# A change to a kernel

A Trainium2 kernel in Tile. Each change is traced through the code before it is run; then its result is given, and at the end why.

## The inputs

From the reference program:

~~~python
D_MODEL = 1024
BATCH = 1
SEQ = 1024
DEPTH = 1
DEC_BATCH = 8
DEC_SEQ = 16
PAST_LEN = 256
CHUNK = 64
D_MIX = D_MODEL
D_ATT = D_MIX // 2
HEAD_DIM = 64
N_HEADS = D_ATT // HEAD_DIM
D_CONV = D_MIX - D_ATT
CONV_WIDTH = 31
CONV_STATE = CONV_WIDTH - 1
D_FF = 2816
Q_BLOCK = 128
N_MOD = 9
EPS = 1e-6
D_IN = 3 * D_ATT + N_HEADS + 2 * D_CONV
kernel_name = "fox_conformer_hybrid_stream_step"
_first_inputs = setup_inputs
_narrow_inputs = setup_inputs
~~~

The reference program's inputs, by name, type and shape:

~~~text
x_prompt: float32 [1, 1024, 1024]
x_sample: float32 [8, 16, 1024]
c_prompt: float32 [1, 1024]
c_sample: float32 [8, 1024]
cache_k: float32 [1, 8, 256, 8, 64]
cache_v: float32 [1, 8, 256, 8, 64]
cache_logf: float32 [1, 8, 256, 8]
state_conv: float32 [1, 8, 30, 512]
w_ada: float32 [1, 1024, 9216]
b_ada: float32 [1, 9216]
g_ffn1: float32 [1, 1024]
w_up1: float32 [1, 1024, 5632]
w_down1: float32 [1, 2816, 1024]
g_mix: float32 [1, 1024]
w_in: float32 [1, 1024, 2568]
b_f: float32 [1, 8]
g_q: float32 [1, 64]
g_k: float32 [1, 64]
conv_w: float32 [1, 31, 512]
conv_b: float32 [1, 512]
conv_ln_g: float32 [1, 512]
conv_ln_b: float32 [1, 512]
w_out: float32 [1, 1024, 1024]
g_ffn2: float32 [1, 1024]
w_up2: float32 [1, 1024, 5632]
w_down2: float32 [1, 2816, 1024]
g_final: float32 [1, 1024]
~~~

## The kernel

This version passes the check below. Parts that the changes do not touch are left out, as marked.

~~~python
from contextlib import ExitStack
import concourse.bass as bass
import concourse.tile as tile
from concourse import mybir
from concourse._compat import with_exitstack
from concourse.masks import make_identity
F32 = mybir.dt.float32
F32R = mybir.dt.float32r
BF16 = mybir.dt.bfloat16
AF = mybir.ActivationFunctionType
ALU = mybir.AluOpType
AX = mybir.AxisListType
PSUM = bass.MemoryType.PSUM
DRAM = bass.MemoryType.DRAM
P = 128
D = 1024
KD = D // P
SEQ = 1024
NS = 8
TS = 16
NTOK = SEQ + NS * TS
C = 384
NC3 = NTOK // C
DFF = 2816
NF = DFF // P
H = 8
DH = 64
DA = H * DH
DC = 512
CW = 31
ST = CW - 1
PAST = 256
LK = PAST + TS
EPS = 1e-6
NEG = -1e30
U_OFF = 3 * DA + H
WSL = 4 * 264
@with_exitstack
def trunk_layer(
# ... lines 40 to 42 left out
    w_ada, b_ada, g_ffn1, w_up1, w_down1, g_mix, w_in, b_f, g_q, g_k,
    conv_w, conv_b, conv_ln_g, conv_ln_b, w_out, g_ffn2, w_up2, w_down2, g_final,
    y_prompt, y_sample, k_prompt, v_prompt, f_prompt, s_prompt,
    k_sample, v_sample, f_sample, s_sample,
):
    nc = tc.nc
    pe, act, dve, pool_e, sp = nc.tensor, nc.scalar, nc.vector, nc.gpsimd, nc.sync
    def open_pool(name, side, bufs=1, **kw):
        m = tc.tile_pool(name=name, bufs=bufs, side=side, reuse_waits="tile", **kw)
        return m, m.__enter__()
    def close_pool(m):
        m.__exit__(None, None, None)
    const = ctx.enter_context(tc.tile_pool(name="const", bufs=1, side="left"))
    xp = ctx.enter_context(tc.tile_pool(name="xp", bufs=1, side="left"))
    tp = ctx.enter_context(tc.tile_pool(name="tp", bufs=4, side="left"))
    dram = ctx.enter_context(tc.tile_pool(name="dram", bufs=1, space=DRAM))
    def tmp(n, name="tmp", p=P):
        t = tp.tile([P, 768], F32, tag="tmp", name=name)
        return t[:p, :n]
    def r32(ap):
        return ap.bitcast(F32)
    pending = []
    def defer(n, f):
        pending.append([n, f])
    def tick():
        for e in pending:
            e[0] -= 1
        due = [e for e in pending if e[0] <= 0]
        for e in due:
            pending.remove(e)
        for _, f in due:
            f()
    def flush():
        while pending:
            tick()
    class Stream:
        def __init__(self, blocks):
            self.blocks, self.raw, self.hl = blocks, {}, {}
            self.nd = self.ns = 0
            self.sub = pool_e
        def dma(self, n):
            while self.nd < min(n, self.limit):
                src, a, b = self.blocks[self.nd]
                t = self.rawp.tile([P, WSL], F32, tag="raw", name="raw", bufs=3)
                v = t[:, :a * b].rearrange("p (a b) -> p a b", b=b)
                sp.dma_start(v, src)
                self.raw[self.nd] = t[:, :a * b]
                self.nd += 1
        def split(self, n):
            while self.ns < min(n, self.limit):
                self.dma(self.ns + 1)
                _, a, b = self.blocks[self.ns]
                raw = self.raw.pop(self.ns)
                hi = self.pool.tile([P, WSL], F32R, tag="wh", name="wh", bufs=4)
                lo = self.pool.tile([P, WSL], F32R, tag="wl", name="wl", bufs=4)
                act.copy(hi[:, :a * b], raw)
                self.sub.tensor_sub(lo[:, :a * b], raw, r32(hi[:, :a * b]))
                self.hl[self.ns] = tuple(
                    t[:, :a * b].rearrange("p (a b) -> p a b", b=b) for t in (hi, lo)
                )
                self.ns += 1
                self.dma(self.ns + 3)
        def take(self, i):
            self.split(i + 1)
            return self.hl.pop(i)
    def kpn(ap):
        return ap.rearrange("(k p) n -> p k n", p=P)
    def ffn_units():
        u = [("U", 0), ("U", 1)]
        for g in range(NF // 2):
            if 2 * g + 2 < NF:
                u.append(("U", 2 * g + 2))
            u.append(("D", g))
            if 2 * g + 3 < NF:
                u.append(("U", 2 * g + 3))
        return u
    def ffn_blocks(wu, wd):
        out = []
        for kind, i in ffn_units():
            if kind == "U":
                out.append((kpn(wu[:, i * P:(i + 1) * P]), KD, P))
                out.append((kpn(wu[:, DFF + i * P:DFF + (i + 1) * P]), KD, P))
            else:
                for f in (2 * i, 2 * i + 1):
                    out.append((wd[f * P:(f + 1) * P, :].unsqueeze(1), 1, D))
        return out
    QKV = [(1280, 264), (1024, 256), (512, 256), (768, 256), (0, 256), (256, 256)]
    blocks = ffn_blocks(w_up1, w_down1)
    b_u = len(blocks)
    for ct in range(4):
        for half in range(2):
            o = U_OFF + half * DC + ct * P
            blocks.append((kpn(w_in[:, o:o + P]), KD, P))
    b_qkv = len(blocks)
    for c0, n in QKV:
        for kq in range(2):
            blocks.append((kpn(w_in[kq * 512:(kq + 1) * 512, c0:c0 + n]), 4, n))
    b_out = len(blocks)
    for half in range(2):
        for n in range(4):
            blocks.append((kpn(w_out[half * 512:(half + 1) * 512, n * 256:(n + 1) * 256]), 4, 256))
    b_f2 = len(blocks)
    blocks += ffn_blocks(w_up2, w_down2)
    ws = Stream(blocks)
    ident = const.tile([P, P], F32, name="ident")
    identb = const.tile([P, P], BF16, name="identb")
    ones = const.tile([P, P], F32, name="ones")
    onesr = const.tile([P, P], F32R, name="onesr")
    maskd = const.tile([P, P], BF16, name="maskd")
    eps = const.tile([P, 1], F32, name="eps")
    vecs = const.tile([P, 108], F32, name="vecs")
    cw = const.tile([P, 4, CW], F32, name="cw")
    gqc = const.tile([P, 1], F32, name="gqc")
    gkb = const.tile([P, DH], F32, name="gkb")
    bfb = const.tile([P, H], F32, name="bfb")
    mods = const.tile([P, 72, 9], F32, name="mods")
    amod = const.tile([P, 3, KD, 9], F32, name="amod")
    hgate = const.tile([P, 2, KD, 9], F32, name="hgate")
    xt = [xp.tile([P, KD, C], F32, name=f"x{c}") for c in range(NC3)]
    bada = vecs[:, 0:72]
    gnorm = [vecs[:, 72 + 8 * i:80 + 8 * i] for i in range(3)]
    convb, lng, lnb = (vecs[:, 96 + 4 * i:100 + 4 * i] for i in range(3))
    qd = dram.tile([SEQ, DA], F32, name="qd")
    kd = dram.tile([SEQ, DA], F32, name="kd")
    vd = dram.tile([NTOK, DA], F32, name="vd")
    nfd = dram.tile([H, SEQ], F32, name="nfd")
    nfsd = dram.tile([H, NS, LK], F32, name="nfsd")
    mps, ps = open_pool("ps", "left", space=PSUM)
    nb = 7
    def bank(name="b"):
        return ps.tile([P, 512], F32, tag="b", name=name, bufs=nb)
    man = tc.manual_schedule(engines={mybir.EngineType.PE})
    man.__enter__()
    mraw, ws.rawp = open_pool("raw", "left")
    mw, wp = open_pool("w1", "left")
    ws.pool, ws.limit = wp, b_out
    mh, hp = open_pool("h1", "left")
    ma, adp = open_pool("ada", "right")
    mpro, pro = open_pool("pro", "right")
    cst32 = adp.tile([P, KD, 32], F32, tag="cst32", name="cst32")
    xrows = [x_prompt[0, i * P:(i + 1) * P, :] for i in range(8)] + [x_sample.rearrange("s t d -> (s t) d")]
    cwide = pro.tile([9, D], F32, tag="cw", name="cwide")
    vrow = pro.tile([80, P], F32, tag="vrow", name="vrow")
    vrow2 = adp.tile([28, P], F32, tag="vrow2", name="vrow2")
    xin = {}
    def load_x(i):
        xin[i] = pro.tile([P, D], F32, tag="xin", name="xin", bufs=6)
        sp.dma_start(xin[i], xrows[i])
    def load_small():
        for i, v in enumerate((g_mix, g_ffn2)):
            sp.dma_start(vrow2[8 * i:8 + 8 * i, :], v[0].rearrange("(r p) -> r p", p=P))
        for i, v in enumerate((conv_b, conv_ln_g, conv_ln_b)):
            sp.dma_start(vrow2[16 + 4 * i:20 + 4 * i, :], v[0].rearrange("(r p) -> r p", p=P))
        for j in range(2):
            sp.dma_start(gqc[j * DH:(j + 1) * DH, :], g_q.rearrange("o d -> d o"))
        sp.dma_start(gkb, g_k.to_broadcast([P, DH]))
        sp.dma_start(bfb, b_f.to_broadcast([P, H]))
    sp.dma_start(cwide[0:1, :], c_prompt)
    sp.dma_start(cwide[1:9, :], c_sample)
    for i in range(3):
        load_x(i)
    sp.dma_start(vrow[0:72, :], b_ada[0].rearrange("(r p) -> r p", p=P))
    sp.dma_start(vrow[72:80, :], g_ffn1[0].rearrange("(r p) -> r p", p=P))
    make_identity(nc, ident)
    dve.memset(ones, 1.0)
    dve.tensor_copy(onesr, ones)
    dve.memset(eps, EPS)
    dve.tensor_copy(identb, ident)
    pool_e.memset(maskd, 0.0)
    pool_e.affine_select(out=maskd, in_=maskd, pattern=[[-1, P]], compare_op=ALU.is_ge, fill=NEG, base=0, channel_multiplier=1)
    def T(out, in_):
        pe.transpose(out, in_, ident[:in_.shape[0], :in_.shape[0]])
    act.activation(cwide, cwide, AF.Silu)
    pc = bank("pc")
    for k in range(KD):
        T(pc[:, k * 9:(k + 1) * 9], cwide[:, k * P:(k + 1) * P])
    pcv = pc[:, :72].rearrange("p (k s) -> p k s", s=9)
    dve.memset(cst32, 0.0)
    dve.tensor_copy(cst32[:, :, 0:9], pcv)
    def place_vec():
        pv = bank("pv")
        T(pv[:, :80], vrow)
        act.copy(vecs[:, :80], pv[:, :80])
    def place_small():
        pv = bank("pv")
        T(pv[:, :28], vrow2)
        act.copy(vecs[:, 80:], pv[:, :28])
        dve.tensor_scalar(gqc, gqc, DH ** -0.5, None, ALU.mult)
    def place_x(i, t):
        c, o = divmod(i, 3)
        for hf in range(2):
            b = bank("xb")
            for k in range(4):
                T(b[:, k * P:(k + 1) * P], t[:, (hf * 4 + k) * P:(hf * 4 + k + 1) * P])
            dst = xt[c][:, hf * 4:hf * 4 + 4, o * P:(o + 1) * P]
            src = b.rearrange("p (k t) -> p k t", t=P)
            if hf or c:
                act.copy(dst, src)
            else:
                dve.tensor_copy(dst, src)
    SETS = [[2, 0], [3, 1], [4, 5]] + [list(range(j, j + 4)) for j in range(6, 18, 4)]
    KORD = [6, 7, 0, 1, 2, 3, 4, 5]
    STEPS = [(s, k) for s in range(len(SETS)) for k in KORD]
    def finish_mod(j):
        m, ks = j // 2, slice(4 * (j % 2), 4 * (j % 2) + 4)
        sl = mods[:, 4 * j:4 * j + 4, :]
        if m in (1, 4, 7):
            i = m // 3
            dve.scalar_tensor_tensor(
                amod[:, i, ks], sl, 1.0, gnorm[i][:, ks].unsqueeze(2).to_broadcast([P, 4, 9]), ALU.add, ALU.mult)
        elif m in (2, 8):
            dve.tensor_scalar(hgate[:, m // 8, ks], sl, 0.5, None, ALU.mult)
    ada_raw = {}
    def ada_load(n):
        if n >= len(STEPS) or n in ada_raw:
            return
        g, k = STEPS[n]
        js = SETS[g]
        t = adp.tile([P, 2048], F32, tag="araw", name="araw", bufs=2)
        rows = w_ada[0, k * P:(k + 1) * P]
        if js == list(range(js[0], js[0] + len(js))):
            sp.dma_start(t[:, :512 * len(js)], rows[:, 512 * js[0]:512 * (js[-1] + 1)])
        else:
            for i, j in enumerate(js):
                sp.dma_start(t[:, 512 * i:512 * (i + 1)], rows[:, 512 * j:512 * (j + 1)])
        ada_raw[n] = [t[:, 512 * i:512 * (i + 1)] for i in range(len(js))]
    def ada_bulk(g, tags):
        for n in range(g * KD, g * KD + 2):
            ada_load(n)
        ts = []
        for j, tag in zip(SETS[g], tags):
            ts.append(hp.tile([P, 6, 512], F32, tag=tag, name="abulk"))
        for k in range(0, 6, 2):
            for j, t in zip(SETS[g], ts):
                sp.dma_start(t[:, k:k + 2], kpn(w_ada[0, k * P:(k + 2) * P, j * 512:(j + 1) * 512]))
        for k in range(6):
            ada_raw[g * KD + 2 + k] = [t[:, k] for t in ts]
    ada_n, ada_p, ada_ev = [0], [None], []
    def ada_mm():
        n = ada_n[0]
        ada_n[0] += 1
        g, k = STEPS[n]
        js = SETS[g]
        first, last = n % KD == 0, n % KD == KD - 1
        if first:
            ada_p[0] = ps.tile([P, 512], F32, tag="pa", name="pa", bufs=1)
        pa = ada_p[0]
        for i, raw in enumerate(ada_raw.pop(n)):
            pe.matmul(pa[32 * i:32 * i + 32, :], lhsT=cst32[:, k, :], rhs=raw, start=first, stop=last)
        if n >= 2 * KD - 2:
            ada_load(n + 2)
        if last:
            ev = tmp(512, "ev", 32 * len(js))
            act.copy(ev, pa[:32 * len(js), :])
            ada_ev.append((js, ev))
    def ada_tail():
        js, ev = ada_ev.pop(0)
        r = 32 * len(js)
        pt = bank("pt")
        for i in range(4):
            T(pt[:, i * r:(i + 1) * r], ev[:, i * P:(i + 1) * P])
        for i, j in enumerate(js):
            ptv = pt[:, :4 * r].rearrange("p (i s) -> p i s", s=r)[:, :, 32 * i:32 * i + 9]
            dve.tensor_tensor(
                mods[:, 4 * j:4 * j + 4, :], ptv, bada[:, 4 * j:4 * j + 4].unsqueeze(2).to_broadcast([P, 4, 9]),
                ALU.add)
            finish_mod(j)
    def ada_group():
        for _ in range(KD):
            ada_mm()
    def run(gen, n):
        for _ in range(n):
            if next(gen, "end") == "end":
                return False
        return True
    hh, hl = {}, {}
    rstd = {}
    ssq = {}
    def stats_a(c):
        x = xt[c]
        acc = tmp(768, "acc").rearrange("p (k t) -> p k t", t=C)
        act.activation(acc, x[:, 0:2, :], AF.Square)
        for kk in range(1, 4):
            sq = tmp(768, "sq").rearrange("p (k t) -> p k t", t=C)
            act.activation(sq, x[:, 2 * kk:2 * kk + 2, :], AF.Square)
            dve.tensor_tensor(acc, acc, sq, ALU.add)
        s1 = tmp(C, "s1")
        dve.tensor_tensor(s1, acc[:, 0], acc[:, 1], ALU.add)
        ssq[c] = s1
    rdiag = {}
    def stats_b(c):
        b = bank("nb")
        s1 = ssq.pop(c)
        for o in range(3):
            pe.matmul(b[:, o:o + 1], lhsT=s1[:, o * P:(o + 1) * P], rhs=ones[:, 0:1], start=True, stop=True)
        r3 = tp.tile([P, 4], F32, tag="r3", name="r3", bufs=2)[:, :3]
        act.activation(r3, b[:, :3], AF.Sqrt, scale=1.0 / D, bias=eps)
        dve.reciprocal(r3, r3)
        rh = tp.tile([P, C], F32R, tag="rstd", name="rh", bufs=2)
        rl = tp.tile([P, C], F32R, tag="rstd", name="rl", bufs=2)
        for o in range(3):
            sl = slice(o * P, (o + 1) * P)
            act.activation(rh[:, sl], ident, AF.Copy, scale=r3[:, o:o + 1])
            dve.scalar_tensor_tensor(rl[:, sl], ident, r3[:, o:o + 1], r32(rh[:, sl]), ALU.mult, ALU.subtract)
        rdiag[c] = rh, rl
    def stats_c(c):
        b = bank("rb")
        rh, rl = rdiag.pop(c)
        pe.matmul(b[:, :C], lhsT=onesr, rhs=rh, start=True, stop=False)
        pe.matmul(b[:, :C], lhsT=onesr, rhs=rl, start=False, stop=True)
        rstd[c] = b[:, :C]
    def norm_apply(c, i, part=range(4)):
        A = amod[:, i]
        S = mods[:, (3 * i) * 8:(3 * i + 1) * 8, :]
        x, r = xt[c], rstd[c]
        if 0 in part:
            hh[c] = hp.tile([P, KD, C], F32R, tag=f"hh{c}", name=f"hh{c}")
            hl[c] = hp.tile([P, KD, C], F32R, tag=f"hl{c}", name=f"hl{c}")
        n = C if c < 2 else 256
        for k2 in part:
# ... lines 363 to 369 left out
            if c == 2 and k2 % 2:
# ... lines 371 to 379 left out
                dve.tensor_sub(hl[c][:, ks, n:], tk, r32(hh[c][:, ks, n:]))
    def mm3(out, wk, mv, first, last):
        (wh, wl), (mh_, ml_) = wk, mv
        pe.matmul(out, lhsT=wh, rhs=mh_, start=first, stop=False)
        pe.matmul(out, lhsT=wh, rhs=ml_, start=False, stop=False)
        pe.matmul(out, lhsT=wl, rhs=mh_, start=False, stop=last)
    def residual(c, dt, b, gate):
        xs = xt[c][:, dt, :]
        n = C if c < 2 else 256
        dve.scalar_tensor_tensor(xs[:, :n], b[:, :n], gate[:, dt, 0:1], xs[:, :n], ALU.mult, ALU.add)
        if c == 2:
            t = tmp(P, "rs")
            dve.tensor_tensor(
                t.rearrange("p (s t) -> p s t", t=TS), b[:, 256:C].rearrange("p (s t) -> p s t", t=TS),
                gate[:, dt, 1:9].unsqueeze(2).to_broadcast([P, NS, TS]), ALU.mult)
            dve.tensor_tensor(xs[:, 256:], xs[:, 256:], t, ALU.add)
    def glu_mm(c, w0, w1):
        pa, pb = bank("ua"), bank("ub")
        for b, (wh, wl) in ((pa, w0), (pb, w1)):
            for k in range(KD):
                mm3(b[:, :C], (wh[:, k, :], wl[:, k, :]), (hh[c][:, k, :], hl[c][:, k, :]), k == 0, k == KD - 1)
            tick()
        return pa, pb
    def ffn(base, gate, after, first=None, middle=None):
        gt = {}
        units = ffn_units()
        wts = {}
        def get(ui):
            for i in (base + 2 * ui, base + 2 * ui + 1):
                wts[i] = ws.take(i)
            if units[ui][0] == "U":
                gt[units[ui][1]] = tuple(gp.tile([P, NTOK], F32R, tag=t, name=t, bufs=3) for t in ("gh", "gl"))
        def swiglu(ui, c, pa, pb):
            with tc.high_priority(100):
                sg = tmp(C, "sg")
                act.activation(sg, pa[:, :C], AF.Silu)
                g32 = tmp(C, "g32")
                dve.tensor_tensor(g32, pb[:, :C], sg, ALU.mult)
                cs = slice(c * C, (c + 1) * C)
                gh, gl = gt[units[ui][1]]
                act.copy(gh[:, cs], g32)
                dve.tensor_sub(gl[:, cs], g32, r32(gh[:, cs]))
        def up(ui, c):
            i0 = base + 2 * ui
            swiglu(ui, c, *glu_mm(c, wts[i0], wts[i0 + 1]))
        def down(ui, c, mid=None):
            cs = slice(c * C, (c + 1) * C)
            i = units[ui][1]
# ... lines 428 to 445 left out
                def part(k, i):
                    wh, wl = wts[base + i]
                    mm3(bs[i][:, :C], (wh[:, k, :], wl[:, k, :]), (hh[c][:, k, :], hl[c][:, k, :]), k == 0, k == KD - 1)
# ... lines 449 to 475 left out
    ws.limit = 4
# ... lines 477 to 480 left out
    for _ in range(2):
# ... lines 482 to 484 left out
    for _ in range(6):
# ... lines 486 to 492 left out
    ws.limit = b_out
    def chain(c, i):
        stats_b(c)
        def f():
            stats_c(c)
            norm_apply(c, i)
        defer(1, f)
    def first(part=None, get=None):
        if part is None:
            load_small()
# ... lines 503 to 522 left out
        for _ in range(4):
# ... lines 524 to 538 left out
    def ada_tick():
        if ada_ev:
            ada_tail()
        if ada_n[0] < len(STEPS):
            ada_mm()
            defer(1 if ada_n[0] < 3 * KD or ada_n[0] % KD == 0 else 4, ada_tick)
        elif ada_ev:
            defer(1, ada_tick)
    close_pool(mpro)
    mg, gp = open_pool("g1", "right")
    def next_norm(i, lag):
        def f(c):
            stats_a(c)
            defer(lag[c], lambda: chain(c, i))
        return f
# ... lines 554 to 559 left out
    ws.sub = pool_e
    mu, up_ = open_pool("u", "right")
    u = [up_.tile([P, ST + SEQ + NS * (ST + TS)], F32, tag=f"u{ct}", name=f"u{ct}") for ct in range(4)]
    acc = [up_.tile([P, NTOK], F32, tag=f"acc{ct}", name=f"acc{ct}") for ct in range(4)]
    usv = [t[:, ST + SEQ:].rearrange("p (s t) -> p s t", t=ST + TS) for t in u]
    mask_s = up_.tile([TS, H, TS], BF16, name="mask_s")
    qts = up_.tile([P, 4, P], F32, name="qts")
    kts = up_.tile([P, 4, P], F32, name="kts")
    pool_e.memset(mask_s, 0.0)
    pool_e.affine_select(out=mask_s, in_=mask_s, pattern=[[0, H], [1, TS]], compare_op=ALU.is_ge, fill=NEG, base=0, channel_multiplier=-1)
    for ct in range(4):
        pool_e.memset(u[ct][:, 0:ST], 0.0)
    for half in range(2):
# ... lines 573 to 575 left out
    def place_taps():
        b = bank("cwT")
        for ct in range(4):
            T(b[:, CW * ct:CW * (ct + 1)], cwrow[:, ct * P:(ct + 1) * P])
        act.copy(cw, b[:, :4 * CW].rearrange("p (c j) -> p c j", j=CW))
    def old_states(half):
        st = acc[half][:4 * ST, :DC]
        b = bank("stb")
        for ct in range(4):
            T(b[:, ct * 120:(ct + 1) * 120], st[:, ct * P:(ct + 1) * P])
        for ct in range(4):
            act.copy(usv[ct][:, half * 4:half * 4 + 4, 0:ST],
                     b[:, ct * 120:(ct + 1) * 120].rearrange("p (s t) -> p s t", t=ST))
# ... lines 589 to 592 left out
    def conv_taps():
        for ct in range(4):
            av = acc[ct][:, SEQ:].rearrange("p (s t) -> p s t", t=TS)
            cv = ps.tile([P, SEQ], F32, tag="cv", name="cv", bufs=1)
# ... lines 597 to 607 left out
    def glu(ct, c, w0, w1):
        pa, pb = glu_mm(c, w0, w1)
        sg = tmp(C, "sg")
        act.activation(sg, pb[:, :C], AF.Sigmoid)
        n = C if c < 2 else 256
        dve.tensor_tensor(u[ct][:, ST + c * C:ST + c * C + n], pa[:, :n], sg[:, :n], ALU.mult)
        if c == 2:
            dve.tensor_tensor(
                usv[ct][:, :, ST:], pa[:, 256:C].rearrange("p (s t) -> p s t", t=TS),
                sg[:, 256:].rearrange("p (s t) -> p s t", t=TS), ALU.mult)
# ... lines 618 to 627 left out
    def conv_states():
        t2 = tmp(DC, "us2")
        for ct in range(4):
            act.copy(t2[:, ct * P:(ct + 1) * P].rearrange("p (s t) -> p s t", t=TS), usv[ct][:, :, ST:])
        defer(2, lambda: conv_states_out(t2))
# ... lines 633 to 646 left out
    flw = up_.tile([P, P], F32, tag="fl", name="fl")
    fl = flw[:, :9 * H].rearrange("p (a b) -> p a b", b=H)
    lf = up_.tile([P, 9, H], F32, tag="lf", name="lf")
    kflat = k_prompt[0, 0].rearrange("t h d -> t (h d)"), k_sample[0].rearrange("s t h d -> (s t) (h d)")
    vflat = v_prompt[0, 0].rearrange("t h d -> t (h d)"), v_sample[0].rearrange("s t h d -> (s t) (h d)")
    def out_rows(flat, tt):
        return flat[0][tt * P:(tt + 1) * P] if tt < 8 else flat[1]
# ... lines 654 to 676 left out
    def cumulate():
# ... lines 678 to 690 left out
        fn = up_.tile([H, P], F32, tag="fl", name="fn")
# ... lines 692 to 709 left out
    def sample_rows(cb):
        return (kts if cb < 4 else qts)[:, 2 * (cb % 2):2 * (cb % 2) + 2, :].rearrange("p a t -> p (a t)")
    def sample_t(cb):
        b = bank("q8T")
        dst = sample_rows(cb)
        for p in range(2):
            T(b[:, p * P:(p + 1) * P], dst[:, p * P:(p + 1) * P])
        if cb < 4:
            act.copy(dst, b[:, :256])
        else:
            act.activation(dst, b[:, :256], AF.Copy, scale=gqc)
    ld = {}
    def a_load(p):
        ts = []
        for nm, src in (("qp", qd), ("kp", kd), ("vp", vd)):
            t = ws.rawp.tile([P, WSL], F32, tag="raw", name=nm, bufs=3)[:, :8 * P].rearrange("p (i n) -> p i n", n=P)
            sp.dma_start(t, src[0:SEQ, p * P:(p + 1) * P].rearrange("(i t) n -> t i n", t=P))
            ts.append(t)
        ld[p] = ts
    room = []
    def k_load(s):
        if s == 0:
            room.append(up_.tile([P, 1416], F32, tag="u0", name="room0"))
        sp.dma_start(room[0][:, :2 * DA].rearrange("p (a n) -> p a n", a=2),
                     cache_k[0, s].rearrange("(a p) h d -> p a (h d)", p=P))
    for cb, (c0, n) in enumerate(QKV):
# ... lines 736 to 738 left out
        for tt in [8] + list(range(8)):
# ... lines 740 to 757 left out
            else:
                rr = up_.tile([P, 4], F32, tag="rr", name="rr", bufs=3)
# ... lines 760 to 790 left out
    def ln_gen():
        def chsum(c):
            sl = slice(c * C, (c + 1) * C)
            a = tmp(C, "lna")
            dve.tensor_tensor(a, acc[0][:, sl], acc[1][:, sl], ALU.add)
            dve.tensor_tensor(a, a, acc[2][:, sl], ALU.add)
            dve.tensor_tensor(a, a, acc[3][:, sl], ALU.add)
            return a
        def chsq(c):
            sl = slice(c * C, (c + 1) * C)
            a = tmp(C, "lna")
            act.activation(a, acc[0][:, sl], AF.Square)
            for ct in range(1, 4):
                q = tmp(C, "lnq")
                act.activation(q, acc[ct][:, sl], AF.Square)
                pool_e.tensor_tensor(a, a, q, ALU.add)
            return a
        def total(a):
            b = (bank2 if ps2 else bank)("lnb")
            pe.matmul(b[:, :C], lhsT=ones, rhs=a, start=True, stop=True)
            return b
        def center(c, a):
            b = total(a)
            sl = slice(c * C, (c + 1) * C)
            for ct in range(4):
                dve.scalar_tensor_tensor(acc[ct][:, sl], b[:, :C], -1.0 / DC, acc[ct][:, sl], ALU.mult, ALU.add)
        def scale(c, a):
            b = total(a)
            sl = slice(c * C, (c + 1) * C)
            r = tmp(C, "lnr")
            act.activation(r, b[:, :C], AF.Sqrt, scale=1.0 / DC, bias=eps)
            dve.reciprocal(r, r)
            for ct in range(4):
                dve.tensor_tensor(acc[ct][:, sl], acc[ct][:, sl], r, ALU.mult)
# ... lines 825 to 834 left out
        for ct in range(4):
# ... lines 836 to 840 left out
            th = up_.tile([P, NTOK], F32R, tag=f"u{ct}", name=f"yh{ct}")
            tl = up_.tile([P, NTOK], F32R, tag=f"acc{ct}", name=f"yl{ct}")
# ... lines 843 to 853 left out
    oth = op_.tile([P, 4, NTOK], F32R, name="oth")
    otl = op_.tile([P, 4, NTOK], F32R, name="otl")
    mps2, ps2 = open_pool("ps2", "left", space=PSUM)
    def bank2(name="b2", tag="b", bufs=3):
        return ps2.tile([P, 512], F32, tag=tag, name=name, bufs=bufs)
    mat, ap_ = open_pool("at", "left")
    room += [up_.tile([P, 1416], F32, tag=f"u{i}", name=f"room{i}") for i in range(1, 4)]
# ... lines 861 to 864 left out
    KT = room[2][:, :4 * LK].rearrange("p (a t) -> p a t", a=4)
# ... lines 866 to 873 left out
    def v_load(s):
        sp.dma_start(vc, cache_v[0, s].rearrange("(a p) h d -> p a (h d)", p=P))
        sp.dma_start(vn[:TS], vd[SEQ + s * TS:SEQ + (s + 1) * TS])
# ... lines 877 to 910 left out
    def s_b(s):
# ... lines 912 to 917 left out
        st = ap_.tile([P, 4], F32, tag="st", name="sst", bufs=6)
# ... lines 919 to 923 left out
    def s_c(s):
        b = bank2("sP")
        for a in range(2):
            T(b[:, a * P:(a + 1) * P], pr[:, a * P:(a + 1) * P])
        T(b[:TS, 256:384], pr[:, PAST:])
        act.copy(pts[:, :256], b[:, :256])
        dve.tensor_copy(pts[:TS, 256:], b[:TS, 256:384])
    def s_d(s):
        b = bank2("sO")
        for a in range(3):
            for p in range(4):
                hs, rows = slice(p * P, (p + 1) * P), slice(32 * p, 32 * p + 32)
                pe.matmul(b[rows, :P], lhsT=pts[:, a * P + p * 32:a * P + (p + 1) * 32],
                          rhs=vc[:, a, hs] if a < 2 else vn[:, hs], start=a == 0, stop=a == 2)
        act.copy(osm, b[:, :P])
    def s_e(s):
        b = bank2("sOT")
        T(b[:, :P], osm)
        for j in range(2):
            rows = slice(j * DH, (j + 1) * DH)
            src = b[rows, :P].rearrange("r (p h q) -> r p h q", p=4, h=2)[:, :, j, :]
            cols = slice(SEQ + s * TS, SEQ + (s + 1) * TS)
            act.copy(oth[rows, :, cols], src)
            dve.tensor_sub(otl[rows, :, cols], src, r32(oth[rows, :, cols]))
    sample = [(f, s) for s in range(NS) for f in (s_a, s_b, s_c, s_d)]
    def sample_to(n):
        while len(sample) > 4 * NS - n and sample:
            f, s = sample.pop(0)
            f(s)
    nfb, Qs, Kh, Vs = {}, {}, {}, {}
    def nf_load(h):
        nfb[h] = ap_.tile([P, SEQ], F32, tag="nfb", name="nfb", bufs=2)
        sp.dma_start(nfb[h], nfd[h:h + 1, :].to_broadcast([P, SEQ]))
    nf_load(0)
    kl_t = [ap_.tile([P, SEQ], F32R, tag=f"kl{i}", name=f"kl{i}") for i in range(2)]
    zt = tmp(512, "zt")
    pool_e.memset(zt[DH:], 0.0)
    for i in range(2):
        for hf in range(2):
            pool_e.tensor_scalar(kl_t[i][DH:, hf * 512:(hf + 1) * 512], zt[DH:], 1.0, 1.0, ALU.mult, ALU.mult)
    def heads(h):
        p, j = divmod(h, 2)
        return *ld[p], slice(j * DH, (j + 1) * DH)
    def k_part(h, hf):
        qp, kp, vp, cols = heads(h)
        if hf == 0:
            Qs[h] = ap_.tile([P, SEQ], F32R, tag="Qs", name="Qs", bufs=2)
            Kh[h] = ap_.tile([P, SEQ], F32R, tag="Kh", name="Kh", bufs=2)
        sl = slice(hf * 512, (hf + 1) * 512)
        b = bank2("kT")
        for i in range(4):
            T(b[:DH, i * P:(i + 1) * P], kp[:, hf * 4 + i, cols])
        act.copy(Kh[h][:DH, sl], b[:DH])
        dve.tensor_sub(kl_t[h % 2][:DH, sl], b[:DH], r32(Kh[h][:DH, sl]))
        pool_e.tensor_scalar(Kh[h][DH:, sl], r32(Kh[h][:DH, sl]), 1.0, 1.0, ALU.mult, ALU.mult)
    def q_part(h, hf):
        qp, kp, vp, cols = heads(h)
        sl = slice(hf * 512, (hf + 1) * 512)
        b = bank2("qT")
        for i in range(4):
            T(b[:DH, i * P:(i + 1) * P], qp[:, hf * 4 + i, cols])
        act.activation(Qs[h][:DH, sl], b[:DH], AF.Copy, scale=gqc[:DH])
        dve.scalar_tensor_tensor(Qs[h][DH:, sl], b[:DH], gqc[:DH], r32(Qs[h][:DH, sl]), ALU.mult, ALU.subtract)
    def v_part(h):
        qp, kp, vp, cols = heads(h)
        Vs[h] = ap_.tile([P, 8, P], F32R, tag="Vs", name="Vs", bufs=2)
        pool_e.tensor_scalar(Vs[h][:, :, :DH], vp[:, :, cols], 1.0, 1.0, ALU.mult, ALU.mult)
        pool_e.tensor_sub(Vs[h][:, :, DH:], vp[:, :, cols], r32(Vs[h][:, :, :DH]))
        if h % 2 and h + 1 < H:
            a_load((h + 1) // 2)
    def prep(h):
        return [lambda: k_part(h, 0), lambda: q_part(h, 0), lambda: k_part(h, 1),
                lambda: (q_part(h, 1), v_part(h))]
    Tt, pvs, ob = {}, [], [0]
    po2 = ps2.tile([P, 512], F32, tag="o", name="po2", bufs=1)
    s2 = {}
    def scores(h, i):
        j = i // 2
        nk = (i + 1) * P
        if j > 1 or i % 2 == 0:
            s2[0] = ps2.tile([P, 1024], F32, tag="s", name="s", bufs=2)
        s = s2[0] if j > 1 else s2[0][:, i % 2 * 512:i % 2 * 512 + 512]
        qs = Qs[h][:, i * P:(i + 1) * P]
        spans = [(0, min(512, max(256, nk)))]
        if nk > 512:
            spans.append((512, max(256, nk - 512)))
        for a, n in spans:
            has = a <= i * P < a + n
            pe.matmul(s[:, a:a + n], lhsT=qs, rhs=Kh[h][:, a:a + n], start=True, stop=False)
            pe.matmul(s[:, a:a + n], lhsT=qs, rhs=kl_t[h % 2][:, a:a + n], start=False, stop=not has)
            if has:
                pe.matmul(s[:, i * P:nk], lhsT=identb, rhs=maskd, start=False, stop=True)
        t = ap_.tile([P, nk], F32, tag=f"T{i}", name=f"T{i}")
        st = ap_.tile([P, 4], F32, tag="st", name="st", bufs=6)
        dve.tensor_tensor_reduce(t, s[:, :nk], nfb[h][:, :nk], -1.0, 3e38, ALU.add, ALU.min, st[:, 1:2])
        act.activation(t, t, AF.Exp, bias=st[:, 1:2], scale=-1.0, accum_out=st[:, 2:3])
        dve.reciprocal(st[:, 3:4], st[:, 2:3])
        pool_e.tensor_scalar(t, t, st[:, 3:4], 1.0, ALU.mult, ALU.mult)
        Tt[h, i] = t
    def turn(h, j, kt2):
# ... lines 1024 to 1028 left out
        for kk in range(2):
            kt = 2 * kt2 + kk
            if kt <= 2 * j:
                T(b[:, kk * 256:kk * 256 + P], t0[:, kt * P:(kt + 1) * P])
            o1 = kk * 256 + (P if kt <= 2 * j else 0)
            T(b[:, o1:o1 + P], t1[:, kt * P:(kt + 1) * P])
        w = 512 if kt2 < j else 384
        ph = ap_.tile([P, 512], F32R, tag="ph", name="ph", bufs=3)
        pl = ap_.tile([P, 512], F32R, tag="pl", name="pl", bufs=3)
        act.copy(ph[:, :w], b[:, :w])
        dve.tensor_sub(pl[:, :w], b[:, :w], r32(ph[:, :w]))
        def pv():
            for kk in range(2):
                kt = 2 * kt2 + kk
                lo = P if kt == 2 * j + 1 else 0
                for m, pt in enumerate((ph, pl)):
                    pe.matmul(po[:, lo:256], lhsT=Vs[h][:, kt, :], rhs=pt[:, kk * 256:(kk + 1) * 256 - lo],
                              start=kt == 0 and m == 0, stop=kt == 2 * j + 1 and m == 1)
            if kt2 == j:
                out(h, j, po)
        pvs.append(pv)
    def out(h, j, po):
        rows = slice(h % 2 * DH, (h % 2 + 1) * DH)
        t = tp.tile([P, C], F32, tag="rstd", name="ol", bufs=2)[:, :256]
        act.copy(t[:DH], po[DH:])
        dve.tensor_tensor(o32[rows], po[:DH], t[:DH], ALU.add)
        cols = slice(2 * j * P, (2 * j + 2) * P)
        pool_e.tensor_scalar(oth[rows, h // 2, cols], o32[rows], 1.0, 1.0, ALU.mult, ALU.mult)
        pool_e.tensor_sub(otl[rows, h // 2, cols], o32[rows], r32(oth[rows, h // 2, cols]))
    def flush(n):
        while len(pvs) > n:
            pvs.pop(0)()
    JORD = (0, 2, 1, 3)
    stages = [(h, j) for h in range(H) for j in JORD]
    LAG, PVL = 2, 2
    WEAVE = "SBXBSBYB"
    PREP = {1: 1, 2: 1, 3: 2}
    ln = ln_gen()
    sample_to(1)
    for f in prep(0):
        f()
    for n in range(len(stages) + LAG):
        q = {k: [] for k in "SBXY"}
        if n < len(stages):
            h, j = stages[n]
            if n % 4 == 0:
                pieces = prep(h + 1) if h + 1 < H else []
            if n % 4 == 1 and h + 1 < H:
                nf_load(h + 1)
            q["S"] = [lambda h=h, i=2 * j + o: scores(h, i) for o in range(2)]
            for _ in range(PREP.get(n % 4, 0)):
                if pieces:
                    q["X"].append(pieces.pop(0))
        q["Y"].append(lambda n=n: sample_to(n + 1))
        if n >= LAG:
            h, j = stages[n - LAG]
            q["B"] = [lambda h=h, j=j, k=k: (turn(h, j, k), flush(PVL)) for k in range(j + 1)]
        for k in WEAVE:
            if q[k]:
                q[k].pop(0)()
        for k in WEAVE:
            while q[k]:
                q[k].pop(0)()
    flush(0)
    sample_to(4 * NS)
    s_e(NS - 1)
    close_pool(mat)
    close_pool(mps2)
    mps, ps = open_pool("ps3", "left", space=PSUM)
    nb = 8
    ps2 = None
    ws.sub = dve
    mw, wp = open_pool("w2", "left")
    ws.pool, ws.limit = wp, len(blocks)
    gate2 = mods[:, 40:48, :]
    ws.split(b_out + 4)
    for n in range(4):
        wh, wl = ws.take(b_out + n)
        for d2 in range(2):
            for c in range(NC3):
                if (n, d2, c) == (0, 1, 0):
                    man = tc.manual_schedule(engines={mybir.EngineType.PE})
                    man.__enter__()
                b = bank("wo")
                cs = slice(c * C, (c + 1) * C)
                ds = slice(d2 * P, (d2 + 1) * P)
                for k in range(4):
                    mm3(b[:, :C], (wh[:, k, ds], wl[:, k, ds]), (oth[:, k, cs], otl[:, k, cs]), k == 0, k == 3)
                residual(c, 2 * n + d2, b, gate2)
                if c < 2:
                    run(ln, 1)
        ws.split(b_out + 5 + n)
    close_pool(mo)
    mh, hp = open_pool("h2", "left")
    wo = [ws.take(b_out + 4 + n) for n in range(4)]
    for c in range(NC3):
        cs = slice(c * C, (c + 1) * C)
        for n in range(4):
            wh, wl = wo[n]
            for d2 in range(2):
                b = bank("wo")
                ds = slice(d2 * P, (d2 + 1) * P)
                for k in range(4):
                    mm3(b[:, :C], (wh[:, k, ds], wl[:, k, ds]), (yh[k][:, cs], yl[k][:, cs]), k == 0, k == 3)
                residual(c, 2 * n + d2, b, gate2)
            tick()
            if c == NC3 - 1:
                ws.sub = pool_e
                ws.split(b_f2 + n + 1)
        stats_a(c)
        defer(4, lambda c=c: chain(c, 2))
    close_pool(mu)
    mg, gp = open_pool("g2", "right")
    gfb = gp.tile([P, D], F32, tag="gfb", name="gfb")
    yrows = [y_prompt[0, i * P:(i + 1) * P, :] for i in range(8)] + [y_sample.rearrange("s t d -> (s t) d")]
    def final(c, step):
        if step == 0:
            fin[c] = [(gp.tile([P, 4], F32, tag="fst", name="fst", bufs=3), []) for _ in range(3)]
        if step < 2:
            for o in range(3):
                st, bs = fin[c][o]
                b = bank("yb")
                for k in range(4):
                    T(b[:, k * P:(k + 1) * P], xt[c][:, step * 4 + k, o * P:(o + 1) * P])
                sq = tmp(512, "fsq")
                act.activation(sq, b, AF.Square, accum_out=st[:, step:step + 1])
                bs.append(b)
            return
        for o in range(3):
            st, bs = fin[c][o]
            tt = 3 * c + o
            dve.tensor_tensor(st[:, 2:3], st[:, 0:1], st[:, 1:2], ALU.add)
            act.activation(st[:, 2:3], st[:, 2:3], AF.Sqrt, scale=1.0 / D, bias=eps)
            dve.reciprocal(st[:, 3:4], st[:, 2:3])
            for hf in range(2):
                y = gp.tile([P, 512], F32, tag="yo", name="yo", bufs=6)
                dve.scalar_tensor_tensor(y, bs[hf], st[:, 3:4], gfb[:, hf * 512:(hf + 1) * 512], ALU.mult, ALU.mult)
                sp.dma_start(yrows[tt][:, hf * 512:(hf + 1) * 512], y)
    fin = {}
    def finish(c):
        if c < NC3 - 1:
            for step in range(3):
                defer(1, lambda step=step: final(c, step))
    sp.dma_start(gfb, g_final.to_broadcast([P, D]))
    ffn(b_f2, hgate[:, 1], finish, middle=lambda c, dt: c == NC3 - 1 and dt == 5 and final(c, 0))
    final(NC3 - 1, 1)
    final(NC3 - 1, 2)
    man.__exit__(None, None, None)
    close_pool(mg)
    close_pool(mh)
    close_pool(mw)
    close_pool(mraw)
    close_pool(mps)
_INS = [
    "x_prompt", "x_sample", "c_prompt", "c_sample", "cache_k", "cache_v", "cache_logf", "state_conv",
    "w_ada", "b_ada", "g_ffn1", "w_up1", "w_down1", "g_mix", "w_in", "b_f", "g_q", "g_k",
    "conv_w", "conv_b", "conv_ln_g", "conv_ln_b", "w_out", "g_ffn2", "w_up2", "w_down2", "g_final",
]
_OUTS = [
    (1, 1024, 1024), (8, 16, 1024), (1, 1, 1024, 8, 64), (1, 1, 1024, 8, 64), (1, 1, 1024, 8), (1, 1, 30, 512),
    (1, 8, 16, 8, 64), (1, 8, 16, 8, 64), (1, 8, 16, 8), (1, 8, 30, 512),
]
def kernel(**inputs):
    import numpy as _np
    import concourse.bacc as _bacc
    import concourse.tile as _tile
    from concourse.bass_utils import run_bass_kernel_spmd as _run
    nc = _bacc.Bacc("TRN2", target_bir_lowering=False, num_devices=1, dynamic_dma_scratch_size=1024)
    arrays, args = {}, []
    for name in _INS:
        a = _np.ascontiguousarray(inputs[name])
        arrays[f"in_{name}_dram"] = a
        ap = nc.dram_tensor(f"in_{name}_dram", a.shape, F32, kind="ExternalInput").ap()
        if name in ("w_up1", "w_down1", "w_in", "w_out", "w_up2", "w_down2"):
            ap = ap[0]
        args.append(ap)
    for i, shape in enumerate(_OUTS):
        args.append(nc.dram_tensor(f"out_{i}_dram", shape, F32, kind="ExternalOutput").ap())
    with _tile.TileContext(nc) as tc:
        trunk_layer(tc, *args)
    r = _run(nc, [arrays], core_ids=[0])
    return tuple(r.results[0][f"out_{i}_dram"] for i in range(len(_OUTS)))
~~~

## The check

Each version is built for the chip and then run in the instruction-level simulator with its race detector on. The run must end, and the outputs must be finite and agree with the reference within bounds. A version can fail by a data race, a semaphore race, a deadlock, NaN or inf, wrong values, a read of memory that it has not written, or a refusal by the build. The simulator fills memory that was never written with NaN and refuses most reads of bytes that still belong to an earlier tile. Tile gives a tile its slot at its first write; tiles of one tag take their slots in the order in which the code first writes them, while other ready work may be reordered; a deadlock over slots is found when the kernel is built.

## Change 1, to the kernel above

~~~diff
--- before.py
+++ after.py
@@ -142,7 +142,10 @@
         for n in range(4):
             blocks.append((kpn(w_out[half * 512:(half + 1) * 512, n * 256:(n + 1) * 256]), 4, 256))
     b_f2 = len(blocks)
-    blocks += ffn_blocks(w_up2, w_down2)
+    for c in range(NC3):
+        for half in range(2):
+            for i in range(NF // 2):
+                blocks.append((kpn(w_down2[2 * i * P:(2 * i + 2) * P, half * 512:(half + 1) * 512]), 2, 512))
     ws = Stream(blocks)
     ident = const.tile([P, P], F32, name="ident")
     identb = const.tile([P, P], BF16, name="identb")
@@ -158,13 +161,15 @@
     mods = const.tile([P, 72, 9], F32, name="mods")
     amod = const.tile([P, 3, KD, 9], F32, name="amod")
     hgate = const.tile([P, 2, KD, 9], F32, name="hgate")
-    xt = [xp.tile([P, KD, C], F32, name=f"x{c}") for c in range(NC3)]
+    xt = [xp.tile([P, KD, C], F32, tag=f"x{c}", name=f"x{c}") for c in range(NC3)]
     bada = vecs[:, 0:72]
     gnorm = [vecs[:, 72 + 8 * i:80 + 8 * i] for i in range(3)]
     convb, lng, lnb = (vecs[:, 96 + 4 * i:100 + 4 * i] for i in range(3))
     qd = dram.tile([SEQ, DA], F32, name="qd")
     kd = dram.tile([SEQ, DA], F32, name="kd")
     vd = dram.tile([NTOK, DA], F32, name="vd")
+    xd = [dram.tile([P, KD * C], F32, name=f"xd{c}") for c in range(NC3)]
+    gd = dram.tile([NF, P, NTOK], F32, name="gd")
     nfd = dram.tile([H, SEQ], F32, name="nfd")
     nfsd = dram.tile([H, NS, LK], F32, name="nfsd")
     mps, ps = open_pool("ps", "left", space=PSUM)
@@ -1119,9 +1124,47 @@
                     run(ln, 1)
         ws.split(b_out + 5 + n)
     close_pool(mo)
+    SC, (PA, PB) = 2, (0, 1)
+    EARLY = 5
     mh, hp = open_pool("h2", "left")
+    OPS, rs = {}, {}
+    def operands():
+        for m in (2, 3, 4, 5):
+            t = [hp.tile([P, 4, C], F32R, tag=f"op{m}{x}", name=f"op{m}{x}") for x in "hl"]
+            OPS[m] = lambda k, t=t: (t[0][:, k, :], t[1][:, k, :])
+        for m, c in ((1, PB), (6, PA), (7, SC)):
+            t = xp.tile([P, KD, C], F32R, tag=f"x{c}", name=f"op{m}")
+            OPS[m] = lambda k, t=t: (t[:, k, :], t[:, k + 4, :])
+    def rstd_row(c):
+        stats_c(c)
+        rs[c] = smp.tile([P, C], F32, tag=f"rs{c}", name=f"rs{c}")
+        act.copy(rs[c], rstd[c])
+    def normed(kt, i):
+        A, S = amod[:, i], mods[:, 3 * i * 8:(3 * i + 1) * 8, :]
+        t = tmp(768, "hn")
+        for j, c in enumerate((PA, PB)):
+            v = t[:, j * C:(j + 1) * C]
+            sp.dma_start(v, xd[c][:, kt * C:(kt + 1) * C])
+            dve.scalar_tensor_tensor(v, v, A[:, kt, 0:1], rs[c], ALU.mult, ALU.mult)
+        act.activation(t, t, AF.Identity, bias=S[:, kt, 0:1])
+        return t[:, :C], t[:, C:]
+    def build(k, i):
+        b11, b12 = normed(k, i)
+        b21, b22 = normed(k + 4, i)
+        def put(m, v, eng):
+            hi, lo = OPS[m](k)
+            act.copy(hi, v)
+            eng.tensor_sub(lo, v, r32(hi))
+        put(2, b11, pool_e)
+        put(5, b22, pool_e)
+        for m, x, y, op, e1, e2 in ((3, b12, b22, ALU.subtract, dve, pool_e), (4, b21, b11, ALU.subtract, dve, pool_e),
+                                    (1, b11, b22, ALU.add, dve, dve), (6, b11, b12, ALU.add, pool_e, pool_e),
+                                    (7, b21, b22, ALU.add, dve, pool_e)):
+            t = smp.tile([P, 1024], F32, tag="sm", name="sm", bufs=2)[:, :C]
+            e1.tensor_tensor(t, x, y, op)
+            put(m, t, e2)
     wo = [ws.take(b_out + 4 + n) for n in range(4)]
-    for c in range(NC3):
+    for ci, c in enumerate((SC, PA, PB)):
         cs = slice(c * C, (c + 1) * C)
         for n in range(4):
             wh, wl = wo[n]
@@ -1132,12 +1175,138 @@
                     mm3(b[:, :C], (wh[:, k, ds], wl[:, k, ds]), (yh[k][:, cs], yl[k][:, cs]), k == 0, k == 3)
                 residual(c, 2 * n + d2, b, gate2)
             tick()
-            if c == NC3 - 1:
-                ws.sub = pool_e
-                ws.split(b_f2 + n + 1)
+        sp.dma_start(xd[c], xt[c].rearrange("p k t -> p (k t)"))
         stats_a(c)
-        defer(4, lambda c=c: chain(c, 2))
+        if c == SC:
+            defer(3, lambda: chain(SC, 2))
+        else:
+            defer(4 if c == PA else 1, lambda c=c: (stats_b(c), defer(1, lambda: rstd_row(c))))
     close_pool(mu)
+    ws.sub = pool_e
+    msm, smp = open_pool("sm", "right")
+    jobs = [(f, j, 2 * f + j) for f in range(EARLY) for j in range(2)]
+    jobs += [(f, j, 2 * EARLY + 2 * f) for f in range(NF) for j in range(5)]
+    raws = [(f, j) for f in list(range(EARLY)) + list(range(NF)) for j in range(2)]
+    raw_t, raw_free, tiles, used = {}, set(), {}, set()
+    nxt = [0, 0]
+    def pump():
+        while nxt[1] < len(raws) and (nxt[1] < 3 or nxt[1] - 3 in raw_free):
+            f, j = raws[nxt[1]]
+            t = ws.rawp.tile([P, WSL], F32, tag="raw", name="raw", bufs=3)[:, :1024]
+            o = j * DFF + f * P
+            sp.dma_start(t.rearrange("p (a b) -> p a b", b=P), kpn(w_up2[:, o:o + P]))
+            raw_t[nxt[1]] = t
+            nxt[1] += 1
+        while nxt[0] < len(jobs) and (nxt[0] < 6 or nxt[0] - 6 in used):
+            n = nxt[0]
+            f, j, r = jobs[n]
+            main = n >= 2 * EARLY
+            need = [r] if not main else [r + (j == 1)] if j < 2 else [r, r + 1]
+            if any(q not in raw_t for q in need):
+                return
+            if j < 2:
+                v = raw_t[need[0]]
+            else:
+                (a11, a12), (a21, a22) = ((raw_t[q][:, :512], raw_t[q][:, 512:]) for q in need)
+                v = smp.tile([P, 1024], F32, tag="sm", name="sm", bufs=2)
+                if j == 2:
+                    dve.tensor_tensor(v[:, :512], a11, a12, ALU.add)
+                    dve.tensor_tensor(v[:, 512:], a21, a22, ALU.add)
+                elif j == 3:
+                    dve.tensor_tensor(v[:, :512], a11, a22, ALU.add)
+                    pool_e.tensor_tensor(v[:, 512:], a21, a11, ALU.subtract)
+                else:
+                    pool_e.tensor_tensor(v[:, :512], a12, a22, ALU.subtract)
+                    v = v[:, :512]
+            if n % 6 < 4:
+                hi, lo = (wp.tile([P, WSL], F32R, tag=t, name=t, bufs=4) for t in ("wh", "wl"))
+            else:
+                hi, lo = (smp.tile([P, 1024], F32R, tag=t, name=t, bufs=2) for t in ("vh", "vl"))
+            w = 512 if j == 4 else 1024
+            act.copy(hi[:, :w], v)
+            pool_e.tensor_sub(lo[:, :w], v, r32(hi[:, :w]))
+            tiles[n] = tuple(t[:, :w].rearrange("p (k n) -> p k n", n=P) for t in (hi, lo))
+            if not main:
+                raw_free.add(r)
+            elif j == 4:
+                raw_free.update((r, r + 1))
+            nxt[0] += 1
+            if nxt[1] < len(raws) and nxt[1] - 3 in raw_free:
+                pump()
+    def done(n):
+        used.add(n)
+        pump()
+    def std(f, na, ng):
+        pa, pb = bank("ua"), bank("ub")
+        for b, n in ((pa, na), (pb, ng)):
+            wh, wl = tiles[n]
+            for k in range(KD):
+                mm3(b[:, :C], (wh[:, k, :], wl[:, k, :]), (hh[SC][:, k, :], hl[SC][:, k, :]), k == 0, k == KD - 1)
+            tick()
+        sg = tp.tile([P, C], F32, tag="rstd", name="sg", bufs=2)
+        act.activation(sg, pa[:, :C], AF.Silu)
+        dve.tensor_tensor(sg, pb[:, :C], sg, ALU.mult)
+        sp.dma_start(gd[f, :, SC * C:(SC + 1) * C], sg)
+    def product(m, n, o):
+        wh, wl = (t[:, o:o + 4, :] for t in tiles[n])
+        b = bank(f"m{m}")
+        for k in range(4):
+            mm3(b[:, :C], (wh[:, k, :], wl[:, k, :]), OPS[m](k), k == 0, k == 3)
+        return b[:, :C]
+    def seven(f, n):
+        def pair(name):
+            t = tmp(768, name)
+            return t[:, :C], t[:, C:]
+        m3 = product(3, n, 0)
+        done(n)
+        m4 = product(4, n + 1, 4)
+        done(n + 1)
+        m5 = product(5, n + 2, 0)
+        (c3, c4), (a2, b1), (a1, b2), g = pair("sc"), pair("sab"), pair("scd"), tmp(768, "sg")
+        act.copy(c3, m3)
+        dve.tensor_tensor(a2, m5, c3, ALU.add)
+        act.activation(a2, a2, AF.Silu)
+        m2 = product(2, n + 2, 4)
+        done(n + 2)
+        act.copy(c4, m4)
+        dve.tensor_tensor(b1, m2, c4, ALU.add)
+        dve.tensor_tensor(c3, c3, m2, ALU.subtract)
+        dve.tensor_tensor(c4, c4, m5, ALU.subtract)
+        m1 = product(1, n + 3, 0)
+        act.copy(a1, m1)
+        m6 = product(6, n + 3, 4)
+        done(n + 3)
+        dve.tensor_tensor(b2, a1, c3, ALU.add)
+        dve.tensor_tensor(a1, a1, c4, ALU.add)
+        dve.tensor_tensor(b2, m6, b2, ALU.add)
+        dve.tensor_tensor(g[:, C:], b2, a2, ALU.mult)
+        m7 = product(7, n + 4, 0)
+        done(n + 4)
+        dve.tensor_tensor(a1, m7, a1, ALU.add)
+        act.activation(a1, a1, AF.Silu)
+        dve.tensor_tensor(g[:, :C], b1, a1, ALU.mult)
+        sp.dma_start(gd[f, :, PA * C:(PB + 1) * C], g)
+    pump()
+    for f in range(EARLY):
+        std(f, 2 * f, 2 * f + 1)
+        done(2 * f)
+        done(2 * f + 1)
+        if f == 0:
+            defer(3, operands)
+            for k in range(4):
+                defer(4 + k, lambda k=k: build(k, 2))
+    while pending:
+        tick()
+    for f in range(NF):
+        n = 2 * EARLY + 5 * f
+        if f >= EARLY:
+            std(f, n, n + 1)
+        seven(f, n)
+    close_pool(msm)
+    close_pool(mh)
+    ws.nd = ws.ns = b_f2
+    ws.split(b_f2 + 2)
+    mh, hp = open_pool("gt", "left")
     mg, gp = open_pool("g2", "right")
     gfb = gp.tile([P, D], F32, tag="gfb", name="gfb")
     yrows = [y_prompt[0, i * P:(i + 1) * P, :] for i in range(8)] + [y_sample.rearrange("s t d -> (s t) d")]
@@ -1165,12 +1334,45 @@
                 dve.scalar_tensor_tensor(y, bs[hf], st[:, 3:4], gfb[:, hf * 512:(hf + 1) * 512], ALU.mult, ALU.mult)
                 sp.dma_start(yrows[tt][:, hf * 512:(hf + 1) * 512], y)
     fin = {}
-    def finish(c):
+    sp.dma_start(gfb, g_final.to_broadcast([P, D]))
+    gts = {}
+    def g_get(c, f):
+        t = hp.tile([P, C], F32, tag="gr", name="gr", bufs=4)
+        sp.dma_start(t, gd[f, :, c * C:(c + 1) * C])
+        h, l = (hp.tile([P, C], F32R, tag=x, name=x, bufs=NF + 3) for x in ("gh", "gl"))
+        act.copy(h, t)
+        dve.tensor_sub(l, t, r32(h))
+        gts[c, f] = h, l
+    for f in range(3):
+        g_get(0, f)
+    for c in range(NC3):
+        xt[c] = xp.tile([P, KD, C], F32, tag=f"x{c}", name=f"x{c}")
+        sp.dma_start(xt[c].rearrange("p k t -> p (k t)"), xd[c])
+    hgate2 = hgate[:, 1]
+    for c in range(NC3):
+        for half in range(2):
+            bs = [bank("d") for _ in range(4)]
+            for i in range(NF // 2):
+                n = b_f2 + (2 * c + half) * (NF // 2) + i
+                wh, wl = ws.take(n)
+                ws.split(n + 3)
+                for fi in range(2):
+                    f = 2 * i + fi
+                    for d in range(4):
+                        ds = slice(d * P, (d + 1) * P)
+                        mm3(bs[d][:, :C], (wh[:, fi, ds], wl[:, fi, ds]), gts[c, f], f == 0, f == NF - 1)
+                    if half == 0 and f + 3 < NF:
+                        g_get(c, f + 3)
+                    elif half and c + 1 < NC3 and f < 3:
+                        g_get(c + 1, f)
+                tick()
+                if c == NC3 - 1 and half and i == 5:
+                    final(c, 0)
+            for d in range(4):
+                residual(c, 4 * half + d, bs[d], hgate2)
         if c < NC3 - 1:
             for step in range(3):
-                defer(1, lambda step=step: final(c, step))
-    sp.dma_start(gfb, g_final.to_broadcast([P, D]))
-    ffn(b_f2, hgate[:, 1], finish, middle=lambda c, dt: c == NC3 - 1 and dt == 5 and final(c, 0))
+                defer(2 + step, lambda c=c, step=step: final(c, step))
     final(NC3 - 1, 1)
     final(NC3 - 1, 2)
     man.__exit__(None, None, None)
~~~

### Trace

1. The hunks, in order.
 - Blocks after `b_f2`: 66 `w_down2` blocks, `[P,2,512]` each.
 - `xt` gets tags `x{c}`; DRAM tiles `xd` and `gd` are new.
 - Pool `h2`: `operands`, `rstd_row`, `normed`, `build`; operand tiles in `hp` and in `xp` tags `x0..x2`.
 - The w_out second half runs chunks 2, 0, 1, stores `xd`, and has new `defer` counts.
 - Pool `sm` on the right: `pump`, `std`, `product`, `seven`; tags `raw`, `wh/wl`, `vh/vl`, `sm`, `tmp`, `rstd`, and PSUM tag `b`.
 - Tail: pool `gt` with `gr`, `gh/gl`; `xt` reloaded; a down loop with four banks `d`; `final` deferred by `2 + step`.

2. Stream state. `ws.split(b_out+8)` reaches `ns = b_f2`, and its `self.dma(self.ns + 3)` has loaded blocks `b_f2..b_f2+2` into the three `raw` slots. Do those unread tiles block `pump`? Their only accessor is the load DMA, so they free after it. Later `ws.nd = ws.ns = b_f2` reloads them, and `self.raw[self.nd] = t` replaces the old entries before any `pop`. Closed.

3. Deferred work around the pools. Chunk 2 does `defer(3, chain)`. In chunk 0, tick 3 runs `stats_b(2)` and tick 4 runs `stats_c(2); norm_apply(2,2)`. Chunk 0's own `defer(4)` fires on chunk 1's tick 4, leaving `rstd_row(0)` pending. Chunk 1 defers by 1. Then `close_pool(mu)` and the opening of `smp` come first; `std(0)` tick 1 runs `rstd_row(0)` and `stats_b(1)`, tick 2 runs `rstd_row(1)`. So `smp` is bound before `rs[c] = smp.tile(...)`, and both `rs` rows exist before `build(0)`, which fires at tick 4 after `std(0)`, that is during f=2. `operands` fires at tick 3. `build(3)` falls at tick 7, in f=4, before `seven(0)`.

4. Do the operand tiles overwrite `xt` too soon? `op7` takes tag `x2`; xt[2]'s last reads are `norm_apply(2,2)` and its `xd` store, both earlier in the code. `x0` and `x1` are read last by `stats_a` and their stores. `normed` then reads `xd`, not `xt`. The new tile's first write waits on those accessors.

5. Algebra. With a11, a12 the gate halves over k, a21, a22 the up halves, b11/b12 chunks 0/1 for k<4 and b21/b22 for k≥4, the products are m3=a11(b12−b22), m4=a22(b21−b11), m5=(a11+a12)b22, m2=(a21+a22)b11, m1=(a11+a22)(b11+b22), m6=(a21−a11)(b11+b12), m7=(a12−a22)(b21+b22). `a2 = m5+m3` is gate for chunk 1; `b1 = m2+m4` is up for chunk 0; `b2 = m1+m3−m2+m6` is up for chunk 1; `a1 = m1+m4−m5+m7` is gate for chunk 0. These are right. Each DVE instruction in `seven` has at most one PSUM input; Pool sees only SBUF tiles.

6. `pump` slots. First call: raws 0..2 load; job 0 frees raw 0, and the recursion loads raw 3. Jobs 0..5 are built. Job 6 needs `0 in used` and takes `wh` slot four back, which is job 0's; job 10 takes job 4's `vh`. Middle trip f=5: n=35, jobs to 40 exist, `std` reads 35 and 36 without `done`, `seven` reads 35..39. Last f=21: n=115..119, and the job list ends at 10+110=120. Main raws r, r+1 are freed at j==4, letting r+3 and r+4 load. `sm` is read before its reuse. No slot waits on later code here.

7. Space. `h2` holds hh2, hl2 (24576 B) and eight op tiles of 6144 B (49152 B), 73728 B, equal to the old six hh/hl tiles. `sm` holds 3072+8192+16384=27648 B, below the old `g2`. `gt` holds 6144+76800=82944 B, while `g2` loses its gh/gl of 27648 B. No growth in total.

8. `gd` columns. `std` writes 768:1152 for each f, `seven` writes 0:768; every f is covered once. `gh/gl` need 22 plus 3 ahead, which is the 25 of `bufs=NF + 3`. Block index `(2*c + half)*11 + i` agrees with the order of the new blocks; `wh` holds n, n+1, n+2 against 4 slots.

9. PSUM in the down loop: do four open accumulators plus `final` fit the banks? `bs = [bank("d") for _ in range(4)]` writes its four tiles at i=0 with `f == 0`, and they stay live to i=10, where `f == NF - 1`, and then `residual`. All come from tag `b` with `nb = 8`, each 2 KiB, the whole of PSUM per partition according to the Trainium skill's PSUM page (8 banks).
 After c=0, `defer(2 + step, ...)` queues three steps. In c=1, half 0, each i ends in `tick()`:
 - i=0: counts become 1, 2, 3.
 - i=1: `final(0, 0)` takes three banks and does `bs.append(b)`. Live: 4+3=7.
 - i=2: `final(0, 1)` takes three more. The first makes 8; the second needs a ninth.
 - i=3: `final(0, 2)` would read `bs[hf]`, releasing the six.

10. Could anything free a bank for that ninth tile? The `yb` tiles of step 0 are read by `dve.scalar_tensor_tensor(y, bs[hf], ...)` in step 2. Its scalar `st[:, 3:4]` needs `st[:, 1:2]`, from the Square of each o's step-1 bank. For o=0 the step-1 bank is the eighth, so could o=0 finish and release its two banks early? Its reads are emitted at i=3, but ACT and DVE may be reordered, and the o=0 chain depends only on banks 5 and 8. `final(0,2)` has no PE instruction. So o=0's work may run while PE waits at o=1's transposes, if the scheduler looks that far ahead.

11. Follow that escape on. With o=0 finished, two slots free; o=1's step-1 tile takes one, o=1 then finishes, and o=2 follows. Its other resources: `yo` bufs=6, `fst` bufs=3, `fsq` tmp bufs=4, all free in code order; the o=0 DVE and ACT instructions precede o=1's there but follow o=1's and o=2's step-1 Squares on ACT. `act.activation(st[:, 2:3], ..., AF.Sqrt)` would have to overtake those Squares, and the `fsq` tiles of the Squares share a tag without any tile of step 2, so tag order does not bar it. Step 9's count is thus not a strict cycle: code order sticks at the ninth bank, reordering on ACT and DVE can free it.

12. Does the slot get released in time in the build? A release depends on all accessors, and the o=0 banks' accessors are the transposes, one Square and one `scalar_tensor_tensor` each. The PE stream is pinned by `manual_schedule`; ACT and DVE are not. Whether the o=0 chain is placed depends on ready work being taken while the o=1 tile waits. In the old `glu_mm` only `ua`, `ub` were open beside six `yb`, exactly 8; here demand in code order is 10.

13. Later: c=2 calls `final(2, 0)` at i==5 of half 1 with 4+3=7 live, and `final(2, 1)` after `residual`. Chunk 1's steps repeat the count of 10 in c=2, half 0.

14. Forecast. Algebra, indices, space and stream restart close. The open place is tag `b`: ten tiles demanded in code order from eight slots, with the d tiles tied to later matmuls on in-order PE. Escape needs ACT and DVE work of step 2 to be scheduled past blocked step-1 work. A build-time deadlock over slots is the likeliest failure; a pass depends on that reordering.

Verdict before the run: it deadlocks (chance of passing: 42 in 100).

### Result

The version passed the check.

## Why change 1 passed

A near version was refused by the build:

~~~text
ValueError: Not enough space for pool "rs" with 3 kb per partition, max_allocated=0 in MemoryType.SB. There was 1.8125 kb per partition left
  Pool allocated at kernel.py:52
  line 1405, in kernel: trunk_layer(tc, *args)
~~~

From that version to this one (the hunks that bear on the fault; 6 others are left out):

~~~diff
--- before.py
+++ after.py
@@ -1128,7 +1128,5 @@
     EARLY = 5
     mh, hp = open_pool("h2", "left")
-    mrs, rsp = open_pool("rs", "left")
-    rs = {c: rsp.tile([P, C], F32, tag=f"rs{c}", name=f"rs{c}") for c in (PA, PB)}
-    OPS = {}
+    OPS, rs = {}, {}
     def operands():
         for m in (2, 3, 4, 5):
@@ -1136,7 +1134,9 @@
             OPS[m] = lambda k, t=t: (t[0][:, k, :], t[1][:, k, :])
         for m, c in ((1, PB), (6, PA), (7, SC)):
-            OPS[m] = lambda k, c=c: (xt[c][:, k, :].bitcast(F32R), xt[c][:, k + 4, :].bitcast(F32R))
+            t = xp.tile([P, KD, C], F32R, tag=f"x{c}", name=f"op{m}")
+            OPS[m] = lambda k, t=t: (t[:, k, :], t[:, k + 4, :])
     def rstd_row(c):
         stats_c(c)
+        rs[c] = smp.tile([P, C], F32, tag=f"rs{c}", name=f"rs{c}")
         act.copy(rs[c], rstd[c])
     def normed(kt, i):
@@ -1179,9 +1181,8 @@
             defer(3, lambda: chain(SC, 2))
         else:
-            defer(3 if c == PA else 1, lambda c=c: (stats_b(c), defer(1, lambda: rstd_row(c))))
+            defer(4 if c == PA else 1, lambda c=c: (stats_b(c), defer(1, lambda: rstd_row(c))))
     close_pool(mu)
     ws.sub = pool_e
     msm, smp = open_pool("sm", "right")
-    operands()
     jobs = [(f, j, 2 * f + j) for f in range(EARLY) for j in range(2)]
     jobs += [(f, j, 2 * EARLY + 2 * f) for f in range(NF) for j in range(5)]
@@ -1298,5 +1304,4 @@
         seven(f, n)
     close_pool(msm)
-    close_pool(mrs)
     close_pool(mh)
     ws.nd = ws.ns = b_f2
~~~

Space is tight in the stretch where `h2` is open while pool `u` is not yet closed. The near version also opened `rs` there: two `[P, C]` F32 tiles, 2 × 1536 = 3072 B. The message gives 3 kb wanted and 1.8125 kb left, and names pool "rs". This version drops that pool and allocates each row by `smp.tile([P, C], F32, tag=f"rs{c}", ...)`, after `close_pool(mu)`.

That requires `rstd_row` to run after `smp` is bound. `defer(4 if c == PA else 1, ...)` ensures it: `stats_b(0)` runs on chunk 1's fourth tick, `rstd_row(0)` on the first tick inside `std(0)`. With the old 3 it would run before `smp` exists (not run).

The other tight place is PSUM tag `b`: four `d` tiles plus six `yb` tiles for eight slots. `manual_schedule(engines={mybir.EngineType.PE})` pins PE only, and `final(0, 2)` issues nothing on PE. Once row block o=0 has both Squares, its ACT and DVE work can release two slots while PE waits for o=1. That this is the order built is likely, inferred from the pass.

The deciding rules are the build's space check (message) and the reordering stated in the check's text.

On a chip. No chip run of this version is shown, and a pass in the simulator leaves that open.

The trace in hindsight. Steps 12 and 14 went wrong. Step 9's count of ten against eight is right, and steps 10 and 11 found the release: `final(0, 2)` has no PE instruction, and no tag makes its o=0 work follow o=1's Square. Step 12 then said this "depends on ready work being taken while the o=1 tile waits" and step 14 made deadlock likeliest, without checking that doubt against the check's own text, which says other ready work may be reordered. `engines={mybir.EngineType.PE}` already left ACT and DVE free.

Step 12's comparison with the old `glu_mm` ("exactly 8") rests on no printed count of the old loop's live banks.

Step 7 compared pool totals but did not look at the stretch where `h2` and `u` are both open, the one the near version overran. Equal `h2` totals of 73728 B close it; only `rs` was added there. Step 3 did trace the `smp` binding correctly.

To carry over. When a change opens more PSUM tiles than a tag has slots, check whether the work that frees at least one of the live tiles runs only on unpinned engines and follows no blocked tile of its own tags. When a small pool is added, check which larger pool is still open at that line.
